# A change to a kernel

A Trainium2 kernel in raw Bass for eight cores. Each change is traced through the code before it is run; then its result is given, and at the end why.

## The inputs

From the reference program:

~~~python
D_MODEL = 1024
BATCH = 8
SEQ = 2048
DEPTH = 2
DEC_BATCH = 128
DEC_SEQ = 4
PAST_LEN = 16384
N_MIXERS = 2
N_RET_LAYERS = (DEPTH + 1) // 2
N_REC_LAYERS = DEPTH // 2
RET_HEADS = 4
RET_DK = D_MODEL // RET_HEADS
RET_DV = 2 * D_MODEL // RET_HEADS
RET_QK = RET_HEADS * RET_DK
RET_VDIM = RET_HEADS * RET_DV
RET_CHUNK = 128
ROPE_BASE = 10000.0
D_RNN = 1280
LRU_BLOCKS = 8
LRU_BS = D_RNN // LRU_BLOCKS
CONV_W = 4
LRU_C = 8.0
D_FF = 2816
ALPHA = (2.0 * DEPTH) ** 0.25
BETA = (8.0 * DEPTH) ** -0.25
LN_EPS = 1e-5
GN_EPS = 1e-6
def setup_inputs(seed: int = 0) -> dict:
    key = jax.random.key(seed)
    ks = jax.random.split(key, 32)
    f32 = jnp.float32
    nrm = lambda k, shape, s: jax.random.normal(k, shape, f32) * s
    u = jax.random.uniform(ks[24], (N_REC_LAYERS, D_RNN), f32, 0.9, 0.999)
    a0 = u ** (1.0 / LRU_C)
    return {
        'x_prompt': nrm(ks[0], (BATCH, SEQ, D_MODEL), 1.0),
        'x_sample': nrm(ks[1], (DEC_BATCH, DEC_SEQ, D_MODEL), 1.0),
        'state_ret': nrm(ks[2], (N_RET_LAYERS, DEC_BATCH, RET_HEADS, RET_DK, RET_DV), 0.5),
        'state_conv': nrm(ks[3], (N_REC_LAYERS, DEC_BATCH, CONV_W - 1, D_RNN), 1.0),
        'state_lru': nrm(ks[4], (N_REC_LAYERS, DEC_BATCH, D_RNN), 0.5),
        'ln_g': 1.0 + nrm(ks[5], (DEPTH, 3, D_MODEL), 0.02),
        'ln_b': nrm(ks[6], (DEPTH, 3, D_MODEL), 0.02),
        'ffn1_w_in': nrm(ks[7], (DEPTH, D_MODEL, 2 * D_FF), D_MODEL ** -0.5),
        'ffn1_w_out': nrm(ks[8], (DEPTH, D_FF, D_MODEL), BETA * D_FF ** -0.5),
        'ffn2_w_in': nrm(ks[9], (DEPTH, D_MODEL, 2 * D_FF), D_MODEL ** -0.5),
        'ffn2_w_out': nrm(ks[10], (DEPTH, D_FF, D_MODEL), BETA * D_FF ** -0.5),
        'ret_w_in': nrm(ks[11], (N_RET_LAYERS, D_MODEL, 2 * RET_QK + 2 * RET_VDIM), D_MODEL ** -0.5),
        'ret_gn_g': 1.0 + nrm(ks[12], (N_RET_LAYERS, RET_VDIM), 0.02),
        'ret_w_out': nrm(ks[13], (N_RET_LAYERS, RET_VDIM, D_MODEL), BETA * RET_VDIM ** -0.5),
        'rec_w_in': nrm(ks[14], (N_REC_LAYERS, D_MODEL, 2 * D_RNN), D_MODEL ** -0.5),
        'rec_conv_w': nrm(ks[15], (N_REC_LAYERS, CONV_W, D_RNN), CONV_W ** -0.5),
        'rec_conv_b': nrm(ks[16], (N_REC_LAYERS, D_RNN), 0.02),
        'rec_w_a': nrm(ks[17], (N_REC_LAYERS, LRU_BLOCKS, LRU_BS, LRU_BS), LRU_BS ** -0.5),
        'rec_b_a': nrm(ks[18], (N_REC_LAYERS, D_RNN), 0.02),
        'rec_w_i': nrm(ks[19], (N_REC_LAYERS, LRU_BLOCKS, LRU_BS, LRU_BS), LRU_BS ** -0.5),
        'rec_b_i': nrm(ks[20], (N_REC_LAYERS, D_RNN), 0.02),
        'rec_lam': jnp.log(a0) - jnp.log1p(-a0),
        'rec_w_out': nrm(ks[21], (N_REC_LAYERS, D_RNN, D_MODEL), BETA * D_RNN ** -0.5),
    }
~~~

## The kernel

This version passes the check below. Parts that the changes do not touch are left out, as marked.

~~~python
import math
from collections import deque
from contextlib import ExitStack
import numpy as np
import concourse.bass as bass
import concourse.mybir as mybir
from concourse.bass_utils import run_bass_kernel_spmd
F32 = mybir.dt.float32
BF16 = mybir.dt.bfloat16
AF = mybir.ActivationFunctionType
ALU = mybir.AluOpType
NCORES = 8
D = 1024
KC = 8
SEQ = 2048
DEC_B = 128
DEC_T = 4
NSAMP = DEC_B // NCORES
NG = 2
PG = SEQ // NG
SG = NSAMP // NG
SCOL = SG * DEC_T
T = PG + SCOL
CN = 512
HEADS = 4
DK = 256
DV = 512
D_RNN = 1280
RC = 10
D_FF = 2816
FJ = 22
PAST = 16384
ALPHA = (2.0 * 2) ** 0.25
LN_EPS = 1e-5
GN_EPS = 1e-6
LRU_C = 8.0
EPOCH_MAX = 8000
QC0 = 256.0
RING = 8
LEAD = 4
NFP = 4
NZQ = 2
NSS = 5
NSB = 3
REG_A = 25600
REG_B = 27200
REG_C = 26880
ENGS = ["sync", "act", "dve", "pool", "pe"]
class DSem:
    def __init__(self, handle):
        self.h = handle
        self.total = 0
class Buf:
    __slots__ = ("name", "w", "r", "dsem", "wt", "rt", "we")
    def __init__(self, name):
        self.name = name
        self.w = None
        self.r = {}
        self.dsem = None
        self.wt = 0.0
        self.rt = 0.0
        self.we = None
class FW:
    def __init__(self, nc, stack):
        self.nc = nc
        self.stack = stack
        self.prog = {e: [] for e in ENGS}
        self.cnt = {e: 0 for e in ENGS}
        self.epoch = {e: 0 for e in ENGS}
        self.seen = {e: {} for e in ENGS}
        self.esems = {}
        self.ndsem = 0
        self.named = {}
        self.out_dsems = []
    def esem(self, eng, epoch):
        k = (eng, epoch)
        if k not in self.esems:
            self.esems[k] = self.stack.enter_context(self.nc.semaphore(f"e_{eng}_{epoch}"))
        return self.esems[k]
    def new_dsem(self, name):
        self.ndsem += 1
        return DSem(self.stack.enter_context(self.nc.semaphore(f"d_{name}_{self.ndsem}")))
    def _need(self, eng, tok):
        if tok is None:
            return
# ... lines 86 to 106 left out
    def _deps(self, eng, reads, writes):
        for b in reads:
            self._need(eng, b.w)
        for b in writes:
            self._need(eng, b.w)
            for t in list(b.r.values()):
                self._need(eng, t)
    def op(self, eng, fn, reads=(), writes=()):
# ... lines 115 to 117 left out
        tok = ("e", eng, ep, self.cnt[eng])
# ... lines 119 to 124 left out
        for b in writes:
            b.w = tok
            b.r = {}
    def dma(self, eng, out, in_, buf, write, is_output=False):
        if write:
            self._deps(eng, (), (buf,))
# ... lines 131 to 139 left out
        tok = ("d", d)
# ... lines 141 to 147 left out
    def finish(self):
        for d in self.out_dsems:
            self._need("sync", ("d", d))
    def replay(self, block):
        prog = self.prog
        def run(name, e):
            for ent in prog[name]:
                if ent[0] == "w":
                    e.wait_ge(ent[1], ent[2])
                else:
                    ins = ent[1](e)
                    ins.then_inc(ent[2], ent[3])
        @block.sync
        def _(e):
            run("sync", e)
        @block.scalar
        def _(e):
            run("act", e)
        @block.vector
        def _(e):
            run("dve", e)
        @block.gpsimd
        def _(e):
            run("pool", e)
        @block.tensor
        def _(e):
            run("pe", e)
class Ev:
    __slots__ = ("on",)
    def __init__(self):
        self.on = False
class Pool:
    def __init__(self, name, items):
        self.name = name
        self.free = list(items)
    def put(self, it):
        self.free.append(it)
class Op:
    __slots__ = ("eng", "fn", "reads", "writes", "cost", "table")
    def __init__(self, eng, fn, reads, writes, cost, table=None):
        self.eng, self.fn, self.reads, self.writes, self.cost, self.table = eng, fn, reads, writes, cost, table
class Dma:
    __slots__ = ("eng", "out", "in_", "buf", "write", "kb", "is_output")
    def __init__(self, eng, out, in_, buf, write, kb, is_output=False):
        self.eng, self.out, self.in_, self.buf, self.write, self.kb, self.is_output = eng, out, in_, buf, write, kb, is_output
HOP = 0.2
HOP_PE = 0.5
HOP_SELF = 0.45
SKIP = 1000000
TABLE_US = 1.3
PERM = {"silu": {"silu", "tanh"}, "gelu": {"gelu", "tanh"}, "exp": {"exp", "tanh"}, "lnexp": {"ln", "exp"},
        "sqrt": {"sqrt"}, None: set()}
SET_OF = {"silu": "silu", "gelu": "gelu", "exp": "exp", "tanh": "exp", "ln": "lnexp", "sqrt": "sqrt"}
class Strand:
    __slots__ = ("gen", "prio", "req", "seq")
    def __init__(self, gen, prio, seq):
        self.gen, self.prio, self.seq = gen, prio, seq
        self.req = None
class Sched:
    def __init__(self, fw):
        self.fw = fw
        self.te = {e: 0.0 for e in ENGS}
        self.dma_t = 0.0
        self.table = None
        self.strands = []
        self.seq = 0
    def spawn(self, gen, prio):
        s = Strand(gen, prio, self.seq)
        self.seq += 1
        self.strands.append(s)
        self.advance(s, None)
    def advance(self, s, val):
        try:
            s.req = s.gen.send(val)
        except StopIteration:
            s.req = None
            self.strands.remove(s)
# ... lines 225 to 314 left out
class Region:
    def __init__(self, ap_f32, nbytes):
        self.ap = ap_f32
        self.nbytes = nbytes
        self.off = 0
        self.bufs = []
        self.legacy = {}
        self.lt = 0.0
    def reset(self):
        leg = dict(self.legacy)
        for b in self.bufs:
            toks = list(b.r.values())
            if b.w is not None:
                toks.append(b.w)
            for t in toks:
                if t[0] == "e":
                    k = ("e", t[1])
                    o = leg.get(k)
                    if o is None or (o[2], o[3]) < (t[2], t[3]):
                        leg[k] = t
                else:
                    leg[("d", id(t[1]))] = t
            self.lt = max(self.lt, b.wt, b.rt)
        self.legacy = leg
        self.bufs = []
        self.off = 0
    def buf(self, name, dsem=None):
        b = Buf(name)
        b.r = dict(self.legacy)
        b.rt = self.lt
        b.dsem = dsem
        self.bufs.append(b)
        return b
    def alloc(self, shape_free, dtype):
        esz = 4 if dtype == F32 else 2
        n = int(np.prod(shape_free))
        nb = (n * esz + 31) // 32 * 32
        assert self.off + nb <= self.nbytes, f"region overflow {self.off}+{nb}>{self.nbytes}"
        a = self.ap[:, self.off // 4:(self.off + nb) // 4]
        self.off += nb
        if dtype != F32:
            a = a.bitcast(dtype)
        a = a[:, 0:n]
        if len(shape_free) == 2:
            a = a.rearrange("p (a b) -> p a b", a=shape_free[0])
        elif len(shape_free) == 3:
            a = a.rearrange("p (a b c) -> p a b c", a=shape_free[0], b=shape_free[1])
        return a
def _layout(entries):
    lay = {}
    off = 0
    for name, w in entries:
        lay[name] = (off, w)
        off += w
    return lay, off
CT_LAY, CT_W = _layout([("tri", 512), ("ksc", 16), ("kdec", 16), ("geps", 16), ("triS", 32), ("kscS", 4), ("kdecS", 4),
                        ("gepsS", 4), ("colmask", SG * 32), ("rowmask", SG), ("lneps", 1), ("quarter", 1), ("one", 1),
                        ("ident", 128)])
PT_LAY, PT_W = _layout([("ln_g", 48), ("ln_b", 48), ("gn_g", 16), ("conv_w", 40), ("conv_b", 10),
                        ("b_a", 10), ("b_i", 10), ("lam", 10)])
LGAM = np.log1p(-np.exp2(-5.0 - np.arange(HEADS)))
def build_ctab():
    c = np.zeros((128, CT_W), np.float64)
    def put(name, a, rows=128):
        o, w = CT_LAY[name]
        c[0:rows, o:o + w] = a
# ... lines 381 to 394 left out
    bb, tt = m32 // 4, m32 % 4
# ... lines 396 to 399 left out
    o, _ = CT_LAY["colmask"]
# ... lines 401 to 408 left out
QC = [float(np.exp(LGAM[h] * QC0)) for h in range(HEADS)]
CD = [float(np.exp(LGAM[h] * CN)) for h in range(HEADS)]
CDS = [float(np.exp(LGAM[h] * 4.0)) for h in range(HEADS)]
def build_rot():
    half = DK // 2
    inv = (10000.0 ** (-np.arange(half, dtype=np.float32) / np.float32(half))).astype(np.float32)
    rot = np.zeros((NG, 128, 2, T), np.float32)
    for g in range(NG):
        pos = np.concatenate([np.arange(g * PG, (g + 1) * PG), np.tile(PAST + np.arange(DEC_T), SG)]).astype(np.float32)
        ang = (pos[None, :] * inv[:, None]).astype(np.float32)
        rot[g, :, 0, :] = np.cos(ang)
        rot[g, :, 1, :] = np.sin(ang)
    return rot
def rec_gate_kcs():
    res = []
    for fo in range(5):
        lo, hi = fo * 128, fo * 128 + 127
        b0, b1 = lo // 160, hi // 160
        ilo, ihi = b0 * 160, b1 * 160 + 159
        res.append(list(range(ilo // 128, ihi // 128 + 1)))
    return res
GATE_KCS = rec_gate_kcs()
GATE_TILES = [(fo, kc) for fo in range(5) for kc in GATE_KCS[fo]]
REC_PAIRS = [(0, 1), (2, 3), (4,), (5, 6), (7, 8), (9,)]
def item_list():
    items = []
    def ffn(nm, l):
        items.extend((f"{nm}in{l}", j, 2048) for j in range(FJ))
        items.extend((f"{nm}out{l}", j, 2048) for j in range(11))
# ... lines 438 to 449 left out
ITEMS = item_list()
def fm(v, nchunk):
    return np.ascontiguousarray(v.reshape(nchunk, 128).T)
def tiles_of(W, nk, noc):
    t = W.reshape(nk, 128, noc, 128).transpose(2, 0, 1, 3).reshape(noc * nk, 128, 128)
    return t.reshape(-1, 16, 128, 128).transpose(0, 2, 1, 3).reshape(-1, 128, 2048)
def kc_cols(W):
    return W.reshape(KC, 128, W.shape[1]).transpose(1, 0, 2).reshape(128, KC * W.shape[1])
def prep_shared(inp):
# ... lines 459 to 461 left out
    for l in range(2):
        for nm, wi, wo in (("f1", "ffn1_w_in", "ffn1_w_out"), ("f2", "ffn2_w_in", "ffn2_w_out")):
            W = f(inp[wi][l])
# ... lines 465 to 477 left out
    W = f(inp["rec_w_in"][0])
# ... lines 479 to 497 left out
    def put(name, a):
        o, w = PT_LAY[name]
        pt[:, o:o + w] = a
# ... lines 501 to 513 left out
def prep_core(inp, c):
    f = lambda a: np.asarray(a, dtype=np.float32)
    xp = f(inp["x_prompt"][c])
    xs = f(inp["x_sample"][c * NSAMP:(c + 1) * NSAMP]).reshape(NSAMP * DEC_T, D)
    xall = np.concatenate([xp, xs], axis=0)
    d = {"xT": np.ascontiguousarray(xall.reshape(SEQ + NSAMP * DEC_T, KC, 128).transpose(2, 1, 0))}
    d["sret"] = np.ascontiguousarray(f(inp["state_ret"][0, c * NSAMP:(c + 1) * NSAMP]))
    sc = f(inp["state_conv"][0, c * NSAMP:(c + 1) * NSAMP])
    d["sconvT"] = np.ascontiguousarray(sc.reshape(NG, SG, 3, RC, 128).transpose(0, 4, 3, 1, 2))
    sl = f(inp["state_lru"][0, c * NSAMP:(c + 1) * NSAMP])
    d["slruT"] = np.ascontiguousarray(sl.reshape(NG, SG, RC, 128).transpose(0, 3, 2, 1))
    return d
def build_program():
    nc = bass.Bass("TRN2", target_bir_lowering=False)
    NTOK = SEQ + NSAMP * DEC_T
    def din(name, shape):
        return nc.dram_tensor(name, list(shape), F32, kind="ExternalInput").ap()
    def dout(name, shape):
        return nc.dram_tensor(name, list(shape), F32, kind="ExternalOutput").ap()
    xT_d = din("xT", [128, KC, NTOK])
# ... lines 534 to 540 left out
    yT_d = dout("yT", [128, KC, NTOK])
# ... lines 542 to 548 left out
    with st:
        fw = FW(nc, st)
        sc = Sched(fw)
        def sb(name, shape, dt):
            return st.enter_context(nc.sbuf_tensor("s_" + name, list(shape), dt))
        xa_t = sb("xa", [128, KC, T], F32)
        xb_t = sb("xb", [128, KC, T], BF16)
# ... lines 556 to 569 left out
        lnS_t = sb("lnS", [128, 2, SCOL], F32)
        tS_t = sb("tS", [128, KC, SCOL], F32)
        regA_t = sb("regA", [128, REG_A // 4], F32)
        regB_t = sb("regB", [128, REG_B // 4], F32)
        regC_t = sb("regC", [128, REG_C // 4], F32)
        ps_t = [st.enter_context(nc.psum_tensor(f"ps{i}", [128, 512], F32)) for i in range(8)]
        regs = [Region(regA_t[:], REG_A), Region(regB_t[:], REG_B)]
        regC = Region(regC_t[:], REG_C)
        PS = Pool("ps", [(ps_t[i], Buf(f"ps{i}")) for i in range(8)])
        FP = Pool("fp", [(fp_t[i], Buf(f"fp{i}")) for i in range(NFP)])
        ZQ = Pool("zq", [(zq_t[i], Buf(f"zq{i}")) for i in range(NZQ)])
        SA = Pool("sa", [(sa_t[i], Buf(f"sa{i}")) for i in range(4)])
        xa_b = [[Buf(f"xa{c}_{k}") for k in range(KC)] for c in range(2)] + [Buf("xaS")]
        xb_b = [[Buf(f"xb{c}_{k}") for k in range(KC)] for c in range(2)] + [Buf("xbS")]
        ring_b = [Buf(f"wb{i}") for i in range(RING)]
        s32_b = [[Buf(f"s32_{h}_{f}") for f in range(2)] for h in range(HEADS)]
        ctab_b, ptab_b, pder_b = Buf("ctab"), Buf("ptab"), Buf("pder")
        ident_b, ones_b, onesf_b = Buf("ident"), Buf("ones"), Buf("onesf")
        hc_b = [Buf(f"hc{i}") for i in range(RC)]
        cc_b = [Buf(f"cc{i}") for i in range(RC)]
        zqS_b, lnS_b, tS_b = Buf("zqS"), Buf("lnS"), Buf("tS")
        def CT(name, lo=0, hi=None, rows=128):
            o, w = CT_LAY[name]
            hi = w if hi is None else hi
            return ctab_t[0:rows, o + lo:o + hi]
        def PT(name, lo, hi=None):
            o, w = PT_LAY[name]
            hi = lo + 1 if hi is None else hi
            return ptab_t[:, o + lo:o + hi]
        def PD(lo, hi=None):
            return pder_t[:, lo:(lo + 1 if hi is None else hi)]
        def mm(out, ob, pairs, reads, start=True, stop=True):
            def fn(e):
                ins = None
                n = len(pairs)
                for i, (l, r) in enumerate(pairs):
                    ins = e.matmul(out, l, r, start=(start and i == 0), stop=(stop and i == n - 1))
                return ins
            n = pairs[0][1].shape[-1]
            cost = len(pairs) * (n / 2400.0 + 0.006) * (4 if pairs[0][1].dtype == F32 else 1)
            return Op("pe", fn, tuple(reads), (ob,), cost)
        def tr(trips, ob, reads):
            def fn(e):
                ins = None
                for o, i, idn in trips:
                    ins = e.transpose(o, i, idn)
                return ins
            return Op("pe", fn, tuple(reads) + (ident_b,), (ob,), 0.065 * len(trips))
        def width(ap):
            n = 1
            for s in ap.shape[1:]:
                n *= s
            return n
        TAB = {AF.Silu: "silu", AF.Exp: "exp", AF.Ln: "ln", AF.Tanh: "tanh", AF.Sqrt: "sqrt", AF.Gelu_apprx_tanh: "gelu"}
        def act(out, in_, func, reads, writes, bias=None, scale=None):
            def fn(e):
                kw = {}
                if bias is not None:
                    kw["bias"] = bias
                if scale is not None:
                    kw["scale"] = scale
                return e.activation(out=out, in_=in_, func=func, **kw)
            return Op("act", fn, tuple(reads), tuple(writes), 0.2 + width(out) * 0.00085 + (0.1 if scale is not None else 0), TAB.get(func))
        def tt(eng, out, a, b, op, reads, writes):
            n = width(out)
            cost = 0.15 + n * 0.00105 if eng == "dve" else 0.2 + n * 0.0022
            return Op(eng, lambda e: e.tensor_tensor(out=out, in0=a, in1=b, op=op), tuple(reads), tuple(writes), cost)
        def stt(eng, out, a, s, b, op0, op1, reads, writes):
            n = width(out)
            cost = 0.15 + n * 0.00105 if eng == "dve" else 0.2 + n * 0.0022
            return Op(eng, lambda e: e.scalar_tensor_tensor(out=out, in0=a, scalar=s, in1=b, op0=op0, op1=op1),
                      tuple(reads), tuple(writes), cost)
        def ts(eng, out, a, s1, s2, op0, op1, reads, writes):
            n = width(out)
            cost = 0.1 + n * 0.0009 if eng == "dve" else 0.2 + n * 0.0012
            def fn(e):
                if op1 is None:
                    return e.tensor_scalar(out=out, in0=a, scalar1=s1, scalar2=None, op0=op0)
                return e.tensor_scalar(out=out, in0=a, scalar1=s1, scalar2=s2, op0=op0, op1=op1)
            return Op(eng, fn, tuple(reads), tuple(writes), cost)
        def cp(eng, out, a, reads, writes):
            n = width(out)
            cost = 0.1 + n * 0.0009 if eng == "dve" else 0.15 + n * 0.0009
            return Op(eng, lambda e: e.tensor_copy(out=out, in_=a), tuple(reads), tuple(writes), cost)
        def mset(eng, out, val, writes):
            return Op(eng, lambda e: e.memset(out, val), (), tuple(writes), 0.1 + width(out) * 0.0005)
        MUL, ADD, SUB = ALU.mult, ALU.add, ALU.subtract
        def init():
            yield ths[0].xb0[6]
            yield Dma("sync", ptab_t[:], ptab_d[:, :], ptab_b, True, 100)
            yield Dma("sync", ctab_t[:], ctab_d[:, :], ctab_b, True, 500)
            yield mset("dve", ones_t[:], 1.0 / D, (ones_b,))
            yield mset("dve", onesf_t[:], 1.0 / D, (onesf_b,))
            for h in range(HEADS):
                for f in range(2):
                    yield mset("pool", s32_t[:, h, f, :], 0.0, (s32_b[h][f],))
            for i in range(RC):
                yield mset("pool", hc_t[:, i:i + 1], 0.0, (hc_b[i],))
                yield mset("pool", cc_t[:, i, :], 0.0, (cc_b[i],))
            yield ts("dve", pder_t[:, 0:96], ptab_t[:, 0:96], ALPHA, None, MUL, None, (ptab_b,), (pder_b,))
            yield cp("dve", ident_t[:], CT("ident"), (ctab_b,), (ident_b,))
            yield act(PD(96, 106), PT("lam", 0, 10), AF.Exp, (ptab_b,), (pder_b,), scale=-1.0)
            yield act(PD(96, 106), PD(96, 106), AF.Ln, (pder_b, ctab_b), (pder_b,), bias=CT("one"), scale=1.0)
            yield ts("dve", PD(96, 106), PD(96, 106), -0.5 * LRU_C, None, MUL, None, (pder_b,), (pder_b,))
            yield ts("dve", PD(106, 116), PT("b_a", 0, 10), 0.5, None, MUL, None, (ptab_b,), (pder_b,))
            yield ts("dve", PD(116, 126), PT("b_i", 0, 10), 0.5, None, MUL, None, (ptab_b,), (pder_b,))
        NIT = len(ITEMS)
        loaded = [False] * (NG * NIT)
        class Th:
            def __init__(self, ci):
                self.ci = ci
                self.c0 = ci * CN
                self.samp = ci == 1
                self.pos = 0
                self.xb = [Ev() for _ in range(KC)]
                self.xa = [Ev() for _ in range(KC)]
                self.xbS, self.xaS = Ev(), Ev()
                self.xb0 = self.xb
            def prio(self):
                if self.ci == 1:
                    return 1.0
                return 0.5 if self.pos - ths[1].pos < LEAD else 1.5
        ths = [Th(0), Th(1)]
        def loader():
            for i in range(NG * NIT):
                if i == 1:
                    yield ths[0].xb0[3]
                if i == 2:
                    yield ths[0].xb0[5]
                if i >= RING:
                    yield lambda i=i: ths[0].pos > i - RING and ths[1].pos > i - RING
                nm, k, used = ITEMS[i % NIT]
                yield Dma("pool", ring_t[i % RING][:, 0:used], wts_d[i % NIT, :, 0:used], ring_b[i % RING], True, used / 2)
                loaded[i] = True
        def getw(th):
            i = th.pos
            if th.ci == 1:
                yield lambda: ths[0].pos > i
            yield lambda: loaded[i]
            return ring_t[i % RING], ring_b[i % RING]
        def xcols(g, ci):
            return g * PG + ci * CN if ci < 2 else SEQ + g * SCOL
        gate = {"ev": Ev()}
        def loadx(th, g, kc, exb, exa):
            ci, c0 = th.ci, th.c0
            xs = xa_t[:, kc, c0:c0 + CN]
            o = xcols(g, ci)
            if g == 0 and ci == 1:
                yield gate["ev"]
                xa_b[ci][kc].r["gate"] = gate["tok"]
            yield Dma("sync", xs, xT_d[:, kc, o:o + CN], xa_b[ci][kc], True, 256)
            if kc % 2:
                yield cp("pool", xb_t[:, kc, c0:c0 + CN], xs, (xa_b[ci][kc],), (xb_b[ci][kc],))
            else:
                yield act(xb_t[:, kc, c0:c0 + CN], xs, AF.Copy, (xa_b[ci][kc],), (xb_b[ci][kc],))
            exb[kc].on = True
            yield ts("dve", xs, xs, ALPHA, None, MUL, None, (xa_b[ci][kc],), (xa_b[ci][kc],))
            exa[kc].on = True
        def loadxS(g, exb, exa):
            xs = xa_t[:, :, PG:T]
            o = xcols(g, 2)
            if g == 0:
                yield gate["ev"]
                xa_b[2].r["gate"] = gate["tok"]
            yield Dma("sync", xs, xT_d[:, :, o:o + SCOL], xa_b[2], True, 128)
            yield act(xb_t[:, :, PG:T], xs, AF.Copy, (xa_b[2],), (xb_b[2],))
            exb.on = True
            yield ts("dve", xs, xs, ALPHA, None, MUL, None, (xa_b[2],), (xa_b[2],))
            exa.on = True
        def evac(th, oc, it, half, zc, xaev):
            po, pob = it
            ci, c0 = th.ci, th.c0
            yield xaev[oc]
            xs = xa_t[:, oc, c0:c0 + CN]
            b = xa_b[ci][oc]
            if half:
                yield stt("dve", xs, po[:, :], 0.5, xs, MUL, ADD, (pob, b), (b,))
            else:
                yield tt("dve", xs, po[:, :], xs, ADD, (pob, b), (b,))
            PS.put(it)
            zc[oc] += 1
        def evacS(it, half, zcS, xaev):
            po, pob = it
            yield xaev
            xs = xa_t[:, :, PG:T]
            pv = po[:, 0:KC * SCOL].rearrange("p (k n) -> p k n", k=KC)
            if half:
                yield stt("dve", xs, pv, 0.5, xs, MUL, ADD, (pob, xa_b[2]), (xa_b[2],))
            else:
                yield tt("dve", xs, pv, xs, ADD, (pob, xa_b[2]), (xa_b[2],))
            PS.put(it)
            zcS[0] += 1
        def out_pass(th, nk, src, srcS, half, zc, zcS):
            t = 0
            itS = None
            while t < 8 * nk:
                w, wb = yield from getw(th)
                tt_ = 0
                while tt_ < 16 and t < 8 * nk:
                    oc, k = divmod(t, nk)
                    m = min(16 - tt_, nk - k)
# ... lines 771 to 778 left out
                    yield mm(it[0][:, :], it[1], [(wts[i], ss[i][0]) for i in range(m)], [wb] + [s[1] for s in ss],
                             start=(k == 0), stop=(k + m == nk))
                    if th.samp:
                        if itS is None:
                            itS = yield PS
                        ss = []
# ... lines 785 to 788 left out
                        yield mm(itS[0][:, oc * SCOL:(oc + 1) * SCOL], itS[1], [(wts[i], ss[i][0]) for i in range(m)],
                                 [wb] + [s[1] for s in ss], start=(k == 0), stop=(k + m == nk))
                    if k + m == nk:
                        sc.spawn(evac(th, oc, it, half, zc, th.xa), -1)
                    t += m
                    tt_ += m
                th.pos += 1
            if th.samp:
                sc.spawn(evacS(itS, half, zcS, th.xaS), -1)
        def ln_tail(th, kc, idx, final, g, y, exb, exa):
            ci, c0 = th.ci, th.c0
            z = xa_t[:, kc, c0:c0 + CN]
            zb = xa_b[ci][kc]
            lg, lb = PT("ln_g", idx * 8 + kc), PT("ln_b", idx * 8 + kc)
            if not final:
                yield act(xb_t[:, kc, c0:c0 + CN], z, AF.Identity, (zb, ptab_b), (xb_b[ci][kc],), bias=lb, scale=lg)
                exb[kc].on = True
                def keep():
                    yield ts("dve", z, z, PD(idx * 8 + kc), PD(48 + idx * 8 + kc), MUL, ADD, (zb, pder_b), (zb,))
                    exa[kc].on = True
                sc.spawn(keep(), 3)
                return
            yt, yb = y
            yield act(yt[:, kc, :], yt[:, kc, :], AF.Identity, (yb[kc], ptab_b), (yb[kc],), bias=lb, scale=lg)
            o = xcols(g, ci)
            yield Dma("sync", yT_d[:, kc, o:o + CN], yt[:, kc, :], yb[kc], False, 256, True)
            if g + 1 < NG:
                yield from loadx(th, g + 1, kc, exb, exa)
        def ln(th, idx, final, g, zc, need, exb, exa):
            ci, c0 = th.ci, th.c0
            yield lambda: zc[0] >= need
            q = yield PS
            fp = yield FP
            S, vv = fp[0][:, 0, 0:CN], fp[0][:, 1, 0:CN]
            fb = fp[1]
            zs = [xa_t[:, oc, c0:c0 + CN] for oc in range(KC)]
            zb = xa_b[ci]
            for oc in range(KC):
                yield lambda oc=oc: zc[oc] >= need
                zq = yield ZQ
                yield act(zq[0][:, :], zs[oc], AF.Square, (zb[oc],), (zq[1],))
                yield mm(q[0][:, :], q[1], [(ones_t[:], zq[0][:, :])], (ones_b, zq[1]), start=(oc == 0), stop=(oc == KC - 1))
                ZQ.put(zq)
                if oc == 1:
                    yield tt("pool", S, zs[0], zs[1], ADD, (zb[0], zb[1]), (fb,))
                elif 1 < oc < KC - 1:
                    yield tt("pool", S, S, zs[oc], ADD, (fb, zb[oc]), (fb,))
            p = yield PS
            yield mm(p[0][:, :], p[1], [(onesf_t[:], S), (onesf_t[:], zs[KC - 1])], (onesf_b, fb, zb[KC - 1]))
            yield act(vv, p[0][:, :], AF.Square, (p[1],), (fb,))
            yield tt("dve", vv, q[0][:, :], vv, SUB, (q[1], fb), (fb,))
            PS.put(q)
            yield act(vv, vv, AF.Ln, (fb, ctab_b), (fb,), bias=CT("lneps"), scale=1.0)
            yield act(vv, vv, AF.Exp, (fb,), (fb,), scale=-0.5)
            yield stt("dve", S, p[0][:, :], -1.0, vv, MUL, MUL, (p[1], fb), (fb,))
            PS.put(p)
            y = None
            if final:
                r = regs[ci]
                r.reset()
                y = (r.alloc([KC, CN], F32), [r.buf(f"y{ci}_{k}") for k in range(KC)])
                if th.samp:
                    th.yS = (r.alloc([KC, SCOL], F32), r.buf("yS"))
            left = [KC]
            def apply(kc):
                yield tt("dve", zs[kc], zs[kc], vv, MUL, (zb[kc], fb), (zb[kc],))
                if final:
                    yield tt("dve", y[0][:, kc, :], zs[kc], S, ADD, (zb[kc], fb), (y[1][kc],))
                else:
                    yield tt("dve", zs[kc], zs[kc], S, ADD, (zb[kc], fb), (zb[kc],))
                left[0] -= 1
                if left[0] == 0:
                    FP.put(fp)
                yield from ln_tail(th, kc, idx, final, g, y, exb, exa)
            for kc in range(KC):
                sc.spawn(apply(kc), -0.9 + 0.05 * kc)
        def lnS(th, idx, final, g, zcS, need, exb, exa):
            zb = xa_b[2]
            z = xa_t[:, :, PG:T]
            yield lambda: zcS[0] >= need
            it = yield PS
            p, pb = it
            yield mm(p[:, 0:SCOL], pb, [(onesf_t[:], xa_t[:, kc, PG:T]) for kc in range(KC)], (onesf_b, zb))
            yield act(zqS_t[:], z, AF.Square, (zb,), (zqS_b,))
            yield mm(p[:, SCOL:2 * SCOL], pb, [(ones_t[:], zqS_t[:, kc, :]) for kc in range(KC)], (ones_b, zqS_b))
            r, nm = lnS_t[:, 0, :], lnS_t[:, 1, :]
            yield act(r, p[:, 0:SCOL], AF.Square, (pb,), (lnS_b,))
            yield tt("dve", r, p[:, SCOL:2 * SCOL], r, SUB, (pb, lnS_b), (lnS_b,))
            yield act(r, r, AF.Ln, (lnS_b, ctab_b), (lnS_b,), bias=CT("lneps"), scale=1.0)
            yield act(r, r, AF.Exp, (lnS_b,), (lnS_b,), scale=-0.5)
            yield stt("dve", nm, p[:, 0:SCOL], -1.0, r, MUL, MUL, (pb, lnS_b), (lnS_b,))
            PS.put(it)
            sh = [128, KC, SCOL]
            yield tt("dve", z, z, r.unsqueeze(1).broadcast_to(sh), MUL, (zb, lnS_b), (zb,))
            yield tt("dve", z, z, nm.unsqueeze(1).broadcast_to(sh), ADD, (zb, lnS_b), (zb,))
            G = PT("ln_g", idx * 8, idx * 8 + 8).unsqueeze(2).broadcast_to(sh)
            Bt = PT("ln_b", idx * 8, idx * 8 + 8).unsqueeze(2).broadcast_to(sh)
            yield tt("pool", tS_t[:], z, G, MUL, (zb, ptab_b), (tS_b,))
            if final:
                yield lambda: hasattr_y(th)
                yt, yb = th.yS
                yield tt("pool", yt, tS_t[:], Bt, ADD, (tS_b, ptab_b), (yb,))
                o = xcols(g, 2)
                yield Dma("sync", yT_d[:, :, o:o + SCOL], yt, yb, False, 128, True)
                th.yS = None
                if g + 1 < NG:
                    yield from loadxS(g + 1, exb, exa)
                return
            yield tt("pool", z, tS_t[:], Bt, ADD, (tS_b, ptab_b), (zb,))
            yield act(xb_t[:, :, PG:T], z, AF.Copy, (zb,), (xb_b[2],))
            exb.on = True
            yield ts("pool", z, z, ALPHA, None, MUL, None, (zb,), (zb,))
            exa.on = True
        def hasattr_y(th):
            return th.yS is not None
        ths[1].yS = None
        def begin_ln(th, idx, final, g, need):
            zc = [0] * KC
            zcS = [0]
            exb, exa = [Ev() for _ in range(KC)], [Ev() for _ in range(KC)]
            exbS, exaS = Ev(), Ev()
            sc.spawn(ln(th, idx, final, g, zc, need, exb, exa), 0)
            if th.samp:
                sc.spawn(lnS(th, idx, final, g, zcS, need, exbS, exaS), 0.1)
            def after():
                th.xb, th.xa, th.xbS, th.xaS = exb, exa, exbS, exaS
            return zc, zcS, after
        def wait_x(th):
            for kc in range(KC):
                yield th.xb[kc]
            if th.samp:
                yield th.xbS
        def ffn_evac(th, j, ig, iu, h, hb, ev):
            s = yield SA
            yield act(s[0][:, :], ig[0][:, :], AF.Silu, (ig[1],), (s[1],))
            PS.put(ig)
            yield tt("dve", h[:, j, :], iu[0][:, :], s[0][:, :], MUL, (iu[1], s[1]), (hb,))
            PS.put(iu)
            SA.put(s)
            ev.on = True
            if not gate["ev"].on:
                gate["tok"] = hb.w
                gate["ev"].on = True
        def ffn_evacS(js, it, h, hbs, evs):
            s = yield SA
            n = len(js)
            pv = it[0][:, 0:n * 64].rearrange("p (j a c) -> p j a c", j=n, a=2)
            sv = s[0][:, 0:n * SCOL].rearrange("p (j c) -> p j c", j=n)
            yield act(sv, pv[:, :, 0, :], AF.Silu, (it[1],), (s[1],))
            yield tt("dve", h[:, js[0]:js[0] + n, :], pv[:, :, 1, :], sv, MUL, (it[1], s[1]), [hbs[j] for j in js])
            PS.put(it)
            SA.put(s)
            for j in js:
                evs[j].on = True
        def ffn(th, idx, final, g, pre=None):
            ci, c0 = th.ci, th.c0
            yield from wait_x(th)
            r = regs[ci]
            r.reset()
            h = r.alloc([FJ, CN], BF16)
            hb = [r.buf(f"h{j}") for j in range(FJ)]
            ev = [Ev() for _ in range(FJ)]
            if th.samp:
                hS = r.alloc([FJ, SCOL], BF16)
                hSb = [r.buf(f"hS{j}") for j in range(FJ)]
                evS = [Ev() for _ in range(FJ)]
                js = []
            for j in range(FJ):
                w, wb = yield from getw(th)
                w3 = w[:].rearrange("p (k c) -> p k c", k=KC)
                its = []
                for a in range(2):
                    it = yield PS
                    its.append(it)
                    yield mm(it[0][:, :], it[1], [(w3[:, kc, a * 128:(a + 1) * 128], xb_t[:, kc, c0:c0 + CN]) for kc in range(KC)],
                             [wb] + xb_b[ci])
                sc.spawn(ffn_evac(th, j, its[0], its[1], h, hb[j], ev[j]), -1)
                if th.samp:
                    if not js:
                        itS = yield PS
                    o = len(js) * 64
                    for a in range(2):
                        yield mm(itS[0][:, o + a * 32:o + a * 32 + 32], itS[1],
                                 [(w3[:, kc, a * 128:(a + 1) * 128], xb_t[:, kc, PG:T]) for kc in range(KC)], [wb, xb_b[2]])
                    js.append(j)
                    if len(js) == 8 or j == FJ - 1:
                        sc.spawn(ffn_evacS(js, itS, hS, hSb, evS), -1)
                        js = []
                th.pos += 1
            if pre is not None:
                regC.legacy[("e", "dve")] = hb[12].w
                pre()
            zc, zcS, after = begin_ln(th, idx, final, g, 1)
            yield from out_pass(th, FJ, lambda k: (h[:, k, :], hb[k], ev[k]),
                                (lambda k: (hS[:, k, :], hSb[k], evS[k])) if th.samp else None, True, zc, zcS)
            after()
        s_seq = [[0] * HEADS for _ in range(1)][0]
        shared = {}
        def ret_begin(g):
            regC.reset()
            C = {}
            C["rot"] = (regC.alloc([2, T], F32), regC.buf("rot"))
            C["SST"] = Pool("sst", [(regC.alloc([DV], F32), regC.buf(f"sst{i}")) for i in range(NSS)])
            C["SSB"] = Pool("ssb", [(regC.alloc([DV], BF16), regC.buf(f"ssb{i}")) for i in range(NSB)])
            C["qsm"] = (regC.alloc([2, SG, 32], BF16), regC.buf("qsm"))
            C["KDB"] = Pool("kdb", [(regC.alloc([DK], BF16), regC.buf(f"kdb{i}")) for i in range(3)])
            shared["ret"] = C
            def go():
                yield Dma("sync", C["rot"][0], rot_d[g], C["rot"][1], True, 1000)
# ... lines 998 to 1002 left out
        def state_loader(g, C):
            for h in range(HEADS):
                for b in range(SG):
                    for fc in range(2):
                        u = yield C["SST"]
                        yield Dma("sync", u[0], sret_d[g * SG + b, h, fc * 128:(fc + 1) * 128, :], u[1], True, 256)
                        C["raw"].append(u)
        def state_caster(C):
            for _ in range(HEADS * SG * 2):
                yield lambda: len(C["raw"]) > 0
                u = C["raw"].popleft()
                s = yield C["SSB"]
                yield act(s[0], u[0], AF.Copy, (u[1],), (s[1],))
                C["units"].append((u, s))
        def rope(g, C, its, n, c0, dst, db, ev, pv=None):
            cos, sin = C["rot"][0][:, 0, c0:c0 + n], C["rot"][0][:, 1, c0:c0 + n]
            rb = C["rot"][1]
# ... lines 1020 to 1036 left out
        def evac_copy(it, out, in_, ob, func, ev):
            yield act(out, in_, func, (it[1],), (ob,))
            PS.put(it)
            ev.on = True
        def rstd(gs, gb, lo, n, eps, m):
            mean, var = gs[0:m, lo:lo + n, 6], gs[0:m, lo:lo + n, 7]
            r, nm = gs[0:m, lo:lo + n, 8], gs[0:m, lo:lo + n, 9]
            yield tt("dve", r, var, eps, ADD, (gb, ctab_b), (gb,))
            yield act(r, r, AF.Ln, (gb,), (gb,))
            yield act(r, r, AF.Exp, (gb,), (gb,), scale=-0.5)
            yield stt("dve", nm, mean, -1.0, r, MUL, MUL, (gb,), (gb,))
# ... lines 1048 to 1188 left out
        def ret_unit(g, h, b, f, u, kb, left, R, C, n):
            it = yield PS
            yield mm(it[0][:, :], it[1], [(kb[0][0:32, f * 128:(f + 1) * 128], R["vS"][0][0:32, :])], (kb[1], R["vS"][1]))
            left[0] -= 1
            if left[0] == 0:
                C["KDB"].put(kb)
            yield stt("dve", u[0], u[0], CDS[h], it[0][:, :], MUL, ADD, (it[1], u[1]), (u[1],))
            PS.put(it)
            n[0] += 1
            yield Dma("sync", rets_d[g * SG + b, h, f * 128:(f + 1) * 128, :], u[0], u[1], False, 256, True)
            C["SST"].put(u)
        def retention(th, idx, g):
            ci, c0 = th.ci, th.c0
            yield from wait_x(th)
            C = shared["ret"]
            r = regs[ci]
            r.reset()
            R = {}
            def new(nm, shape, dt=BF16, nb=None):
                R[nm] = (r.alloc(shape, dt), r.buf(f"{nm}{ci}") if nb is None else [r.buf(f"{nm}{ci}_{i}") for i in range(nb)])
# ... lines 1209 to 1302 left out
        def rec_begin(g):
            regC.reset()
            C = {"a": []}
# ... lines 1306 to 1315 left out
            def go():
                yield Dma("sync", C["cvs"][0], sconv_d[g].rearrange("p r b t -> p r (b t)"), C["cvs"][1], True, 120)
                yield Dma("sync", C["lrs"][0], slru_d[g], C["lrs"][1], True, 40)
                yield cp("pool", C["xps"][0].rearrange("p r (b t) -> p r b t", b=SG)[:, :, :, 0:3],
                         C["cvs"][0].rearrange("p r (b t) -> p r b t", b=SG), (C["cvs"][1],), C["xps"][1])
                C["pre"].on = True
            sc.spawn(go(), 2)
        def rec_conv(th, g, F, it, itS, so, xc, xcb, ev, lastS):
# ... lines 1324 to 1328 left out
            C = shared["rec"]
# ... lines 1330 to 1368 left out
        def rec_scan(th, g, F, a, ab, xc, gh, ghb, evg, evf):
            ci = th.ci
            n = CN + (SCOL if th.samp else 0)
            C = shared["rec"]
# ... lines 1373 to 1399 left out
        def rglru(th, idx, g):
            ci, c0 = th.ci, th.c0
            yield from wait_x(th)
            C = shared["rec"]
            r = regs[ci]
# ... lines 1405 to 1417 left out
            for hf in range(2):
# ... lines 1419 to 1450 left out
                for fo in range(5):
# ... lines 1452 to 1457 left out
                    F = hf * 5 + fo
# ... lines 1459 to 1468 left out
                def scans(hf=hf, evr=evr):
                    for fo in range(5):
                        yield evr[fo]
                    for fo in range(5):
                        F = hf * 5 + fo
                        sc.spawn(rec_scan(th, g, F, at[:, fo, :], abs_[fo], xcs[fo], gh[:, F, :], ghb[F], evg[F], evf[F]), -0.5 + 0.01 * fo)
# ... lines 1475 to 1480 left out
                def fin():
                    yield cp("pool", C["cvs"][0].rearrange("p r (b t) -> p r b t", b=SG),
                             C["xps"][0].rearrange("p r (b t) -> p r b t", b=SG)[:, :, :, 4:7], C["xps"][1], (C["cvs"][1],))
                    yield Dma("sync", convs_d[g].rearrange("p r b t -> p r (b t)"), C["cvs"][0], C["cvs"][1], False, 120, True)
                    yield Dma("sync", lrus_d[g], C["lro"][0], C["lro"][1], False, 40, True)
                sc.spawn(fin(), 3)
                if g == NG - 1:
                    def fin2():
                        yield Dma("sync", convp_d[:, :, :], cc_t[:], CCALL, False, 15, True)
                        yield Dma("sync", lrup_d[:, :], hc_t[:], HCALL, False, 5, True)
# ... lines 1491 to 1495 left out
        CCALL, HCALL = Buf("ccall"), Buf("hcall")
        def rec_gelu(th, F, it, itS, so, gh, ghb, ev, lastS):
            yield act(gh[:, F, 0:CN], it[0][:, :], AF.Gelu_apprx_tanh, (it[1],), (ghb,))
            PS.put(it)
            if th.samp:
                yield act(gh[:, F, CN:CN + SCOL], itS[0][:, so:so + SCOL], AF.Gelu_apprx_tanh, (itS[1],), (ghb,))
                if lastS:
                    PS.put(itS)
            ev.on = True
        def thread(th):
            for g in range(NG):
                lead = th.ci == 0
                yield from ffn(th, 0, False, g, (lambda: ret_begin(g)) if lead else None)
                yield from retention(th, 1, g)
                yield from ffn(th, 2, False, g)
                yield from ffn(th, 3, False, g, (lambda: rec_begin(g)) if lead else None)
                yield from rglru(th, 4, g)
                yield from ffn(th, 5, True, g)
        sc.spawn(init(), -5)
        for kc in range(KC):
            sc.spawn(loadx(ths[0], 0, kc, ths[0].xb, ths[0].xa), -4)
        for kc in range(KC):
            sc.spawn(loadx(ths[1], 0, kc, ths[1].xb, ths[1].xa), -3)
        def startS():
            yield from loadxS(0, XS0[0], XS0[1])
# ... lines 1521 to 1530 left out
_CACHE = {}
def kernel(**inputs):
# ... lines 1533 to 1540 left out
    R = list(res.results)
# ... lines 1542 to 1563 left out
~~~

## The check

Each version is built for the chip and then run in the instruction-level simulator with its race detector on. The run must end, and the outputs must be finite and agree with the reference within bounds. A version can fail by a data race, a semaphore race, a deadlock, NaN or inf, wrong values, a read of memory that it has not written, or a refusal by the build. The simulator fills memory that was never written with NaN and refuses most reads of bytes that still belong to an earlier tile.

## Change 1, to the kernel above

~~~diff
--- before.py
+++ after.py
@@ -655,7 +655,9 @@
             return Op(eng, lambda e: e.memset(out, val), (), tuple(writes), 0.1 + width(out) * 0.0005)
         MUL, ADD, SUB = ALU.mult, ALU.add, ALU.subtract
         def init():
-            yield ths[0].xb0[6]
+            yield gate["ev"]
+            ptab_b.r["gate"] = gate["tok"]
+            ctab_b.r["gate"] = gate["tok"]
             yield Dma("sync", ptab_t[:], ptab_d[:, :], ptab_b, True, 100)
             yield Dma("sync", ctab_t[:], ctab_d[:, :], ctab_b, True, 500)
             yield mset("dve", ones_t[:], 1.0 / D, (ones_b,))
@@ -693,9 +695,9 @@
         def loader():
             for i in range(NG * NIT):
                 if i == 1:
-                    yield ths[0].xb0[3]
-                if i == 2:
-                    yield ths[0].xb0[5]
+                    yield from loadxb(ths[0], 0, ths[0].xb, ths[0].xbS)
+                if i == 5:
+                    yield from loadxb(ths[1], 0, ths[1].xb, ths[1].xbS)
                 if i >= RING:
                     yield lambda i=i: ths[0].pos > i - RING and ths[1].pos > i - RING
                 nm, k, used = ITEMS[i % NIT]
@@ -710,19 +712,24 @@
         def xcols(g, ci):
             return g * PG + ci * CN if ci < 2 else SEQ + g * SCOL
         gate = {"ev": Ev()}
+        def loadxb(th, g, exb, exbS):
+            ci, c0 = th.ci, th.c0
+            o = xcols(g, ci)
+            for kc in range(KC):
+                yield Dma("pool", xb_t[:, kc, c0:c0 + CN], xT_d[:, kc, o:o + CN], xb_b[ci][kc], True, 192)
+                exb[kc].on = True
+            if th.samp:
+                o = xcols(g, 2)
+                yield Dma("pool", xb_t[:, :, PG:T], xT_d[:, :, o:o + SCOL], xb_b[2], True, 96)
+                exbS.on = True
         def loadx(th, g, kc, exb, exa):
             ci, c0 = th.ci, th.c0
             xs = xa_t[:, kc, c0:c0 + CN]
             o = xcols(g, ci)
-            if g == 0 and ci == 1:
+            if g == 0:
                 yield gate["ev"]
                 xa_b[ci][kc].r["gate"] = gate["tok"]
             yield Dma("sync", xs, xT_d[:, kc, o:o + CN], xa_b[ci][kc], True, 256)
-            if kc % 2:
-                yield cp("pool", xb_t[:, kc, c0:c0 + CN], xs, (xa_b[ci][kc],), (xb_b[ci][kc],))
-            else:
-                yield act(xb_t[:, kc, c0:c0 + CN], xs, AF.Copy, (xa_b[ci][kc],), (xb_b[ci][kc],))
-            exb[kc].on = True
             yield ts("dve", xs, xs, ALPHA, None, MUL, None, (xa_b[ci][kc],), (xa_b[ci][kc],))
             exa[kc].on = True
         def loadxS(g, exb, exa):
@@ -732,8 +739,6 @@
                 yield gate["ev"]
                 xa_b[2].r["gate"] = gate["tok"]
             yield Dma("sync", xs, xT_d[:, :, o:o + SCOL], xa_b[2], True, 128)
-            yield act(xb_t[:, :, PG:T], xs, AF.Copy, (xa_b[2],), (xb_b[2],))
-            exb.on = True
             yield ts("dve", xs, xs, ALPHA, None, MUL, None, (xa_b[2],), (xa_b[2],))
             exa.on = True
         def evac(th, oc, it, half, zc, xaev):
@@ -907,6 +912,8 @@
             zcS = [0]
             exb, exa = [Ev() for _ in range(KC)], [Ev() for _ in range(KC)]
             exbS, exaS = Ev(), Ev()
+            if final and g + 1 < NG:
+                sc.spawn(loadxb(th, g + 1, exb, exbS), -0.5)
             sc.spawn(ln(th, idx, final, g, zc, need, exb, exa), 0)
             if th.samp:
                 sc.spawn(lnS(th, idx, final, g, zcS, need, exbS, exaS), 0.1)
~~~

### Trace

1. The diff by hunk.
 - `init`: its wait becomes `gate["ev"]`, and `ptab_b` and `ctab_b` receive the gate token as a pseudo-reader.
 - `loader`: at i = 1 and i = 5 it runs `loadxb` for thread 0 and thread 1 instead of waiting on events.
 - New `loadxb`: Pool-queue DMAs from `xT_d` (F32) into `xb_t` (BF16), through `xb_b[ci][kc]` and `xb_b[2]`.
 - `loadx`: thread 0 is gated too at g = 0; the Pool and ACT copies into `xb_t` and `exb[kc].on` are removed.
 - `loadxS`: the ACT copy and `exb.on` are removed.
 - `begin_ln`: for a final norm with a next group it spawns `loadxb(th, g + 1, exb, exbS)`.

2. Does waiting on the gate create a cycle? The gate is turned on in `ffn_evac` after `yield tt("dve", h[:, j, :], ...)`. For thread 0, j = 0 that needs `wait_x`, `getw`, two PSUM banks, one SA slot, and no table. `wait_x(ths[0])` needs eight `xb` events, which `loadxb` sets at loader i = 1, right after item 0 is issued. Thread 0 is not `samp`, so `xbS` is not needed. Neither Silu nor the multiply reads `ctab`, `ptab`, `ones` or `ident`. So gate depends on loader, and init depends on gate; nothing in the first FFN column depends on init. No cycle.

3. Loader by hand. i = 0: item 0 into slot 0. i = 1: eight DMAs for thread 0, then item 1. i = 2, 3, 4: items only. i = 5: eight DMAs for thread 1 plus the sample one, then item 5. i = 8: waits for both `pos > 0`. The first blocking trip is 8, after both x loads, so thread 1's `wait_x` (with `xbS`) is already satisfied. A middle trip, i = 100, is the old text. `ths[1].xb` read at i = 5 must be the initial list: `after()` replaces it only at the end of the first `ffn`, which thread 1 cannot reach before those events. The names match.

4. Is `loadxb` visible where it is used? It is defined after `loader` in the same function body, and so is `gate`; both bodies run only when spawned, and `sc.spawn(init(), -5)` stands at the end. The loader's spawn is not printed, but a generator reaches i = 1 only after it is spawned.

5. Operand legality. `xb_t[:, kc, c0:c0 + CN]` is [128, 512] BF16 and the source is [128, 512] F32: a casting DMA. The Trainium skill's page on DMA says a cast during DMA must be issued from GpSimd; the engine is "pool". Sample part: `xb_t[:, :, PG:T]` is [128, 8, 32] with T = 1056, and the source columns are `o = SEQ + g*32`, at most 2048 + 64 = 2112 = NTOK. In bounds. Partition is dim 0 on the SBUF side and the inner run is contiguous. Prompt columns: g = 1, ci = 1 gives 1536 to 2048, in bounds.

6. Is each `xb` read ordered behind its DMA? The FFN matmul reads `[wb] + xb_b[ci]` and the sample one reads `xb_b[2]`. `_deps` calls `_need(eng, b.w)`, and a DMA's token is `("d", d)`. The event `exb[kc].on` marks only issue, but the token makes PE wait for the transfer's semaphore. `_need` and the body of `dma` are partly left out; the weight ring takes the same printed path, `Dma("pool", ring_t..., ring_b..., True, ...)`, and then a matmul read.

7. Does the early load at the end of group 0 overwrite live data? `begin_ln` in `ffn` stands after `for j in range(FJ)`, so all 22 columns' matmuls that read `xb` have been yielded and recorded in `b.r` for PE. The new DMA does `_deps(eng, (), (buf,))`, which needs `b.w` and every reader. The out projection reads `h`, not `xb`. Later writers of `xb` in that norm: `ln_tail` writes it only under `if not final`; `lnS` returns in the final branch before its ACT copy. So nothing overwrites the new x, and the old x has no reader left.

8. Same-engine gap: a DMA on the Pool queue is not ordered with Pool compute merely by position. Which Pool instruction touches `xb_t`? The removed `cp("pool", xb_t...)` was the printed one. Printed writers now are ACT `Identity` in `ln_tail`, ACT `Copy` in `lnS`, and DMA; the printed readers are PE. The token waits cross engines. Parts of retention and rglru are unseen and claim nothing here.

9. Waits removed with the copies. `loadx` scales `xs` in place; formerly the copy had to read first, through `xa_b`. Now the scale depends only on the DMA through `xa_b[ci][kc]`, and `xb` takes its own unscaled read of `xT_d`, an input nobody writes. The value therefore stays x, not ALPHA·x.

10. Who sets the events for group 1? `exb` and `exbS` come from `loadxb`, `exa` from `loadx`, and `exaS` from `loadxS`; `after()` installs the same lists. `wait_x` on group 1 is met for both threads, including `xbS` for thread 1 by `if th.samp`. Non-final norms still set `exb` in `ln_tail` and `lnS`.

11. Semaphore reuse: each `xb` buffer has one transfer in group 0 and one in group 1. The second waits for PE readers, which themselves stand behind the first transfer's full count. Two in flight on one buffer's count do not arise. At most 17 more DMA semaphores are added; the complete total cannot be formed because `dma` and many buffers are unseen. The printed ones (xa 17, ring 8, a few tables, y and state buffers) suggest room under the 256 on the core, of which some are reserved.

12. Late init: is anything read before it is written? First readers are `ones_t`, `onesf_t` and `CT("lneps")` in the first `ln`, and `ptab`/`pder` in `ln_tail`. If these were emitted before init's writes, tracking would see no writer. Init has priority -5, the lowest number, and wakes at the first `ffn_evac`. Before `ln` come 21 more columns per thread and at least one full output chunk with its `evac`, which needs `xa`. Init's two DMAs go to sync; the two ones memsets have no inputs. The 28 Pool memsets interleave with ring loads, a few microseconds against well over a hundred of FFN matmuls. The scheduler's chooser is left out, so this is an order by large margin rather than by a dependency. Init's `Exp` now competes with the Silu table, but everything before it (pder 0:96, ident) is emitted first, and PD(96..126) serves the recurrent gates, much later.

13. `ptab_b.r["gate"] = gate["tok"]`: `gate["tok"]` is `hb.w`, assigned just before `.on = True`, so it exists on waking. It is an engine token that sync waits for through `_deps`. Thread 0's gated `xa` load: `evac` yields `xaev[oc]`, and the loads need no PSUM, so out_pass banks are freed eventually.

14. Device deadlock: the printed token waits point only to an already emitted instruction, and each queue is in emission order, so a Pool DMA waiting for PE cannot be waited on by that PE work.

15. Weighing: no fault was found. The riskiest access is the early group-1 DMA into `xb_t`, closed by `_deps(eng, (), (buf,))` after all in-projection matmuls; the residue is the late init, which rests on scheduling margin. The forecast is that the version passes.

Verdict before the run: it passes the check (chance of passing: 86 in 100).

### Result

The version failed with a data race.

~~~text
RaceCondition: Single-core race (core 0)
WRITE(s_regA) without proper synchronization with prior op READ(s_regA) that updates d_y0_1_55 to 16, but this WRITE only waited on d_y0_1_55 >= 0. The prior op is SDMA packets on HWDGE queue of SP (qSPDynamicHW) engines 0,1,2,3,4,5,6,7,8,9,10,11,12,13,14,15 (#154 on engine 0).
Prior Instruction I-340 :  SP DMACopy out=[dt.float32@yT_set+2112:[[16896, 128], [1, 512]]] in=[dt.float32@s_regA_set+512:[[6400, 128], [1, 512]]] queue=qSPDynamicHW mode=Copy oob_is_err=True cce_op=AluOpType.bypass single_packet=False ant_dge_precooked=True  update:S[d_y0_1_55]+=16
Current Instruction I-8255 : DVE TensorTensor out=[dt.bfloat16@s_regA_set+1024:[[12800, 128], [1, 512]]] in=[dt.float32@ps0_set:[[512, 128], [1, 512]], dt.bfloat16@s_sa2_set:[[512, 128], [1, 512]]] op=AluOpType.mult  update:S[e_dve_0]++1
~~~

## Trying a fix

The message names s_regA, thread 0's region. I-340, on SP, stores y[:, 1, :] (F32, offset 512, bytes 2048 to 4095) to yT offset 2112, which is kc 1 of group 0. I-8255, on DVE, writes h[:, 2, :] (BF16, offset 1024, bytes 2048 to 3071) with no wait on d_y0_1_55. `ffn` calls `r.reset()` after `wait_x`, and `reset` inherits only tokens already recorded. Formerly `exb` was set in `loadx`, behind the y store. Now `loadxb`, spawned in `begin_ln`, sets it earlier, so the reset can precede the store or even the norm's own reset. The next group's `ffn` must wait until every y and yS store is emitted. The `xa` and `xaS` events say this for both regions; at g = 0 they hang on the gate, so only g > 0 may wait.

~~~diff
--- before.py
+++ after.py
@@ -951,4 +951,9 @@
             ci, c0 = th.ci, th.c0
             yield from wait_x(th)
+            if idx == 0 and g > 0:
+                for kc in range(KC):
+                    yield th.xa[kc]
+                if th.samp:
+                    yield th.xaS
             r = regs[ci]
             r.reset()
~~~

`loadx` follows each y store and `loadxS` follows the yS store, so once all these events are on, `r.reset()` carries the stores' tokens into every h buffer. No cycle arises: group-1 `loadx` and `loadxS` have no gate, and the old copies put the same norm ahead of the next `ffn`. No buffer or semaphore is added. The remaining risk is a second fault in the late init or the casting loads that this race hid; it seems small. Chance of passing: 87 in 100.

The patched version passed the check.

The run confirms that holding `r.reset()` behind the `xa` and `xaS` events removes the race, and no second fault showed; it was not run on a chip. That `dma` records a store's token on its buffer, where `reset` finds it, lies in lines left out; the clean run is the evidence for it. The patch cures the fault. "The next group's `ffn` must wait" is too wide: only `r.reset()` has to. The patch gives up issuing group 1's first in-projection matmuls earlier; the casting loads and late init stay.

## Why change 1 failed

`Region.reset` orders the next tenant only behind tokens already recorded on the old buffers. Before the change, `wait_x` kept that true through events set after the stores. A chip could be harmed: the Trainium skill's DMA page gives the completion semaphore as the ordering an author has, and in the failing version the write of `h[:, 2, :]` does not wait for the y store's semaphore.

The trace in hindsight. Step 10 went wrong by stopping short. It records that "`wait_x` on group 1 is met for both threads" and asks only whether the events get set, not what they had held back. The next printed lines in `ffn` are `r = regs[ci]` and `r.reset()`, and `ln` resets the same region under `if final` for y.

Step 9 lists the waits removed with the copies but considers only `xs` and `xb`. The deleted `exb[kc].on = True` and, in `loadxS`, `exb.on = True` also stood for stores of y and yS already issued. The patched version takes that from `th.xa` and `th.xaS` instead.

Step 7 clears the early load for `xb_t` alone, and step 15 names that as the riskiest access. Reading `Region.buf`, where `b.r = dict(self.legacy)` is a snapshot, would have shown that a reset made early cannot see a later DMA.

A small slip in step 5: `o` is at most 2080, and 2112 is where the slice ends. The counts of 17 buffers and 28 memsets hold.

To carry over. When a change sets an event earlier, list everything its waiter does next. Where that includes a reset which snapshots dependencies of a shared region, check that every earlier use of the region is already recorded.
